# A change to a kernel

A Trainium2 kernel in raw Bass. Each change is traced through the code before it is run; then its result is given, and at the end why.

## The inputs

From the reference program:

~~~python
D_MODEL = 1024
BATCH = 1
SEQ = 256
DEPTH = 4
N_MIXERS = 3
ROPE_THETA = 500000.0
EPS = 1e-6
Q_BLOCK = 128
MASK_VALUE = -1e30
A_HEADS = 8
A_HEAD_DIM = D_MODEL // A_HEADS // 2
A_V_DIM = 2 * A_HEAD_DIM
A_ROT = A_HEAD_DIM // 4
B_HEADS = 16
B_Q_RANK = 384
B_KV_RANK = 256
B_NOPE = 64
B_ROPE = 32
B_V = 64
C_GROUPS = ((128, 1), (512, 4), (2048, 16))
C_HEADS = 16
C_HEAD_DIM = 64
C_ROT = C_HEAD_DIM // 4
C_BLOCK = 64
FFN_DIM = -(-8 * D_MODEL // (3 * 256)) * 256
N_A = (DEPTH + 2) // 3
N_B = (DEPTH + 1) // 3
N_C = DEPTH // 3
DEPTH_2 = 2
POOL_GROUPS = 4
POOL_GROUP_DIM = 64
POOL_WINDOWS = (2, 4, 8, 16)
D_POOL = POOL_GROUPS * POOL_GROUP_DIM
D_CONV = 256
CONV_WIDTH = 31
N_HEADS = 8
N_KV_HEADS = 2
HEAD_DIM = 64
D_ATTN = N_HEADS * HEAD_DIM
D_KV = N_KV_HEADS * HEAD_DIM
IDX_HEADS = 8
IDX_DIM = 64
TOPK_MAX = 256
ROPE_THETA_2 = 10000.0
N_BRANCH = 3
D_IN = sum(IN_SIZES)
D_FF = 2816
FFN_CONV_WIDTH = 3
LN_EPS = 1e-5
DEEPNORM_ALPHA = (2 * DEPTH_2) ** 0.25
def setup_inputs(seed=0):
    out = dict(first_inputs(seed))
    for name, value in second_inputs(seed + 1).items():
        if name != "x":
            out[name + "_2"] = value
    return out
def setup_inputs(seed=0):
    import zlib
    import numpy as np
    out = dict(_drawn_inputs(seed))
    spreads = {}
    factors = {'final_norm': 2.731,
     'a_subln': 2.762,
     'b_q_norm': 8.0,
     'b_kv_norm': 7.553,
     'b_in_2': 5.649,
     'conv_dw_b_2': 8.0,
     'conv_ln_g_2': 8.0,
     'conv_ln_b_2': 21.382,
     'ffn_dw_b_2': 6.285,
     'pool_scale_2': 4.004}
    for name, (base, spread) in spreads.items():
        noise = np.random.default_rng([zlib.crc32(name.encode()), seed]).standard_normal(out[name].shape)
        drawn = base * np.exp(spread * noise) if base else spread * noise
        out[name] = jnp.asarray(drawn.astype(out[name].dtype))
    for name, factor in factors.items():
        out[name] = (out[name] * factor).astype(out[name].dtype)
    return out
~~~

## The kernel

This version passes the check below. Parts that the changes do not touch are left out, as marked.

~~~python
import math
from contextlib import ExitStack
import numpy as np
import concourse.bass as bass
from concourse import mybir
F32 = mybir.dt.float32
F32R = mybir.dt.float32r
I32 = mybir.dt.int32
ALU = mybir.AluOpType
ACT = mybir.ActivationFunctionType
AX = mybir.AxisListType
P = 128
T = 256
NT = T // P
D = 1024
KT = D // P
FFN = 2816
FT = FFN // P
DEPTH, DEPTH_2 = 4, 2
EPS, LN_EPS = 1e-6, 1e-5
ALPHA = (2 * DEPTH_2) ** 0.25
A_HEADS = 8
B_HEADS, B_QR, B_KVR, B_NOPE, B_ROPE, B_V = 16, 384, 256, 64, 32, 64
C_HEADS, C_GROUPS = 16, 3
HD = 64
# ... lines 26 to 30 left out
ROTATED_BEFORE_C = 16
# ... lines 32 to 37 stand in the diff
           for kind, g in [("qk"[z], g) for g in range(C_GROUPS) for z in range(2)] + [("v", g) for g in range(C_GROUPS)]]
# ... lines 39 to 51 left out
A_NORM_AT = {20: (0, 1), 25: (2,), 27: (3,)}
# ... lines 53 to 63 left out
M_UNITS = (["conv_a", "conv_g", "ki", "qi0", "qi1", "vw", "pool", "k", "q0", "q1"] + [("gate", g) for g in range(8)]
           + ["pool_out"] + [("gate", g) for g in range(8, 12)] + ["conv_out"])
# ... lines 66 to 72 stand in the diff
M_CLN_AT = {26: 0, 28: 1, 30: 2, 32: 3}
# ... lines 74 to 81 left out
BANKS = 8
# ... lines 83 to 92 left out
    at, n = {}, 0
    for name, rows in ROWS:
        if name == "ln_in_g_2":
            first, n = n, P
        at[name] = n
# ... lines 98 to 102 left out
ROW, N_FIRST, N_ROWS = row_starts()
ROW_TILES = -(-N_ROWS // P)
class Item:
    def __init__(self, bank, free):
        self.bank, self.free, self.done, self.step_done, self.step_free = bank, free, 0, 0, 0
class Unit:
    def __init__(self, index, loads, span=0, step_done=0):
        self.index, self.loads, self.slot = index, loads, index % SLOTS
        self.span, self.done, self.step_done = span, 0, step_done
    def at(self, i):
        u = Unit(self.index + i * self.span, self.loads)
        u.done = self.done + i * self.step_done
        return u
def build(nc, t, stages=99):
    with ExitStack() as ctx:
        def sb(name, shape, dt=F32, where=None):
            return (where or ctx).enter_context(nc.sbuf_tensor(name, shape, dt))
        def sem(name):
            return ctx.enter_context(nc.semaphore(name))
# ... lines 122 to 125 left out
        hT = sb("hT", [P, KT, T])
        lams = sb("lams", [P, 4])
        h_hi = sb("h_hi", [P, KT, T], F32R)
        h_lo = sb("h_lo", [P, KT, T], F32R)
        sq = sb("sq", [P, KT, T])
        pres = sb("pres", [P, 6 * T])
# ... lines 132 to 134 left out
        ident = sb("ident", [P, P])
        ones = sb("ones", [P, P])
        pcol = sb("pcol", [P, ROW_TILES * P])
        brow = sb("brow", [1, DEPTH_2, 136])
        eps = sb("eps", [P, 4])
        std = sb("std", [P, 16])
        rs = sb("rs", [P, 16])
        std_heads = sb("std_heads", [P, 16])
        rs_heads = sb("rs_heads", [P, 16])
# ... lines 144 to 154 left out
        tiny = idle[:, 3:4]
        banks = [ctx.enter_context(nc.psum_tensor(f"bank{b}", [P, 512], F32)) for b in range(BANKS)]
# ... lines 157 to 180 left out
            Z = sb("Z", [P, 4352], where=area)
# ... lines 182 to 185 left out
        x_t = xT[:].rearrange("p m n -> p (m n)").rearrange("p (t n) -> p t n", t=NT)
        y_g = hT[:].rearrange("p m n -> p (m n)").rearrange("p (t n) -> p t n", t=NT)
        gains = {"sq": sq[:].rearrange("p m n -> p (m n)").rearrange("p (z n) -> p z n", z=2),
# ... lines 189 to 200 stand in the diff
        prow2 = K[:, 2048:2048 + (ROW_TILES - 1) * P].rearrange("p (r n) -> p r n", n=P)
# ... lines 202 to 241 left out
        pe_done = sem("pe_done")
        bank_free = [sem(f"bank_free{b}") for b in range(BANKS)]
# ... lines 244 to 270 left out
        hi_part = sem("hi_part")
# ... lines 272 to 286 stand in the diff
        kr_ready = sem("kr_ready")
# ... lines 288 to 299 left out
        dve_step = sem("dve_step")
# ... lines 301 to 310 left out
        conv_step = sem("conv_step")
# ... lines 312 to 402 left out
        units, items, total = [], {}, [0]
        @block.tensor
        def _(pe):
# ... lines 406 to 408 left out
            def count(s, n=1):
                tally[s.name] = tally.get(s.name, 0) + n
                return tally[s.name]
            def open_item(bank, released=True):
                if uses[bank]:
                    pe.wait_ge(bank_free[bank], uses[bank])
                uses[bank] += released
                return Item(bank, uses[bank])
            def close(ins, *what):
                n_done[0] += 1
                ins.then_inc(pe_done, 1)
                for w in what:
                    w.done = n_done[0]
# ... lines 422 to 436 left out
            def parts(u, width):
                return view(width)(w_hi[u.slot]), view(width)(w_lo[u.slot])
            def product(out, a, b, first, last):
                for n, (x, y) in enumerate(((a[0], b[0]), (a[0], b[1]), (a[1], b[0]))):
                    mm = nc.tensor.matmul(out, x, y, start=(first and n == 0), stop=(last and n == 2),
                                          skip_group_check=True)
                return mm
            def tiles(outs, w, cols, src, k=KT, gate=None, halved=False):
                for j in range(k):
                    if halved and j == k // 2:
                        pe.wait_ge(lo_ready, 1)
                    if gate is not None:
                        pe.wait_ge(h_ready, gate + j + 1)
                    s = [x[:, j, :] for x in src]
                    for m, (o, c) in enumerate(zip(outs, cols)):
                        mm = product(o, [x[:, j, c:c + P] for x in w], s, j == 0 and m == 0, j == k - 1)
                return mm
            def halves(bank):
                return [banks[bank][:, 0:T], banks[bank][:, T:2 * T]]
# ... lines 456 to 540 left out
            def deep(name, l, n_units, src, tag, bank0, ready, looped=False, between=None):
# ... lines 542 to 569 left out
                else:
# ... lines 571 to 591 left out
                    for n in range(9, 11):
                        u = next_unit(deep_loads(name, l, 2 * n))
                        step(u, n, False, n == 10)
# ... lines 595 to 627 stand in the diff
                base = None if src_items else count(h_ready, 4) - 4
# ... lines 629 to 639 left out
            def ffn(name_up, name_down, l, tag, in_tokens=None):
                gate = count(h_ready, KT) - KT
                hid0 = 3 + count(hidden_ready, FT) - FT
# ... lines 643 to 653 stand in the diff
# ... lines 654 to 906 left out
            def attn_c(i):
# ... lines 908 to 910 left out
                S, TT, O = {}, {}, []
# ... lines 912 to 986 left out
# ... lines 987 to 1010 stand in the diff
                ready0 = count(branch_ready, 2) - 2
                it, us, xs = {}, [], []
# ... lines 1013 to 1130 left out
                for n, kind in enumerate(M_UNITS):
                    u = next_unit(loads[kind])
                    us.append(u)
                    if kind == "pool_out":
                        branch(n, kind, (pool_hi, pool_lo), 0)
                        continue
# ... lines 1137 to 1150 stand in the diff
                            mm = nc.tensor.matmul(o, ones[0:1, :], brow[0:1, l, :], start=False, stop=True, skip_group_check=True)
# ... lines 1152 to 1160 stand in the diff
                        between(2 * n + half)
                out, held = [], [next_unit(deep_loads("w_attn_out_2", l, 2 * z)) for z in range(2)]
                for m, z in ((0, 0), (1, 0), (0, 1), (1, 1), (2, 0), (3, 0), (2, 1), (3, 1)):
# ... lines 1164 to 1172 left out
                    if z or m == 3:
                        close(mm, *([out[m]] if z else []), *([held[z]] if m == 3 else []))
# ... lines 1175 to 1181 stand in the diff
                elif kind == "rms":
                    norm[0] = arg
# ... lines 1184 to 1188 left out
                elif kind == "C":
# ... lines 1190 to 1206 stand in the diff
            def load(u, loads):
                for dst, src in loads:
                    sp.dma_start(dst(raw[u.slot]), src).then_inc(landed[u.slot], 16)
            def vector_row(name, l):
# ... lines 1211 to 1218 stand in the diff
                u = units[n]
                if n == SLOTS:
                    for dst, src in ((tab, t["c_tab"]), (rotm, t["c_rotm"][:, 2, :]), (invf, t["c_invf"])):
                        sp.dma_start(dst[:], src).then_inc(consts_landed, 16)
# ... lines 1223 to 1227 left out
                if not u.span:
# ... lines 1229 to 1232 left out
                    else:
                        w = rows_of("a_w_qkv", 0)
                        for a, b, landing in ((0, 4, half_landed), (4, 6, landed[0]), (6, 8, landed[0])):
# ... lines 1236 to 1241 stand in the diff
                            sp.dma_start(gains[where][:, z, :], vector_row(name, l)).then_inc(gains_landed[where], 16)
# ... lines 1243 to 1258 left out
        def _(pool):
# ... lines 1260 to 1268 left out
            def split_hidden():
                def step(j, at, n, i=None):
                    k = tiles_before + n + 1
                    pool.wait_ge(product_ready, k if i is None else i * 3 + k)
                    gp.tensor_copy(hid_hi[:, at], hT[:, j, :]).then_inc(hid_step, 1)
                    pool.wait_ge(hid_step, k if i is None else i * 3 + k)
                    gp.tensor_tensor(hid_lo[:, at], hT[:, j, :], hid_hi[:, at].bitcast(F32),
                                     ALU.subtract).then_inc(hidden_ready, 1)
                for j in range(3):
                    step(j, slice(j * T, (j + 1) * T), j)
                with pool.Fori(1, 7) as i:
# ... lines 1280 to 1292 stand in the diff
                pool.wait_ge(h_ready, added[1])
                gp.tensor_tensor(sq[:, 0:4, :], sq[:, 0:4, :], sq[:, 4:8, :], ALU.add).then_inc(squares_added, 1)
                pool.wait_ge(squares_added, added[2] + 1)
                gp.tensor_tensor(sq[:, 0:2, :], sq[:, 0:2, :], sq[:, 2:4, :], ALU.add).then_inc(squares_added, 1)
                added[2] += 2
            for kind, arg in phases():
# ... lines 1299 to 1322 left out
                            pool.dma_start(poolw[a:a + HD, l, g // 2, a:a + HD], t["pool_w_2"][l, g]).then_inc(poolw_landed, 16)
# ... lines 1324 to 1335 stand in the diff
                    gp.tensor_tensor(conv_h[:, :, PADW:], conv_a[:], conv_y[:], ALU.mult).then_inc(glu_ready, 1)
# ... lines 1337 to 1349 left out
        def _(act):
            tally = {}
            fn = nc.scalar.activation
            def count(s, n=1):
                tally[s.name] = tally.get(s.name, 0) + n
                return tally[s.name]
            def done(x, i=None):
                act.wait_ge(pe_done, x.done if i is None else i * x.step_done + x.done)
            def freed(x):
                act.wait_ge(bank_free[x.bank], x.free)
            def free(ins, x):
                ins.then_inc(bank_free[x.bank], 1)
# ... lines 1362 to 1372 left out
            def refill(u, i=None):
                if i is None and u.index + SLOTS >= total[0]:
                    return
                done(u, i)
                round_unit(u.slot, u.index // SLOTS + 2, i, u.span // SLOTS)
            late = []
# ... lines 1379 to 1386 stand in the diff
                        behind_first()
# ... lines 1388 to 1592 left out
            def attn_c(i):
                us, xs = items[i, "units"], items[i, "x"]
                S, TT, O = items[i, "S"], items[i, "T"], items[i, "O"]
# ... lines 1596 to 1650 left out
            def ffn(tag, before):
                head, body, tail = items[tag, "up"]
                def step(j, n, u, x, i=None):
                    if i is not None or n:
                        refill(u, i)
                    act.wait_ge(bank_free[x.bank], x.free if i is None else i + x.free)
                    fn(pre[j][:, 0:T], pre[j][:, 0:T], ACT.Silu).then_inc(gate_ready, 1)
# ... lines 1658 to 1663 left out
                with act.Fori(1, 7) as i:
                    for j, (u, x) in enumerate(body):
# ... lines 1666 to 1698 stand in the diff
                b0 = ROW["b_in", l]
# ... lines 1700 to 1728 left out
                for t_ in range(2 * len(M_UNITS)):
# ... lines 1730 to 1732 left out
                    if t_ in M_IDX_AT:
                        for hd in (2 * M_IDX_AT[t_], 2 * M_IDX_AT[t_] + 1):
# ... lines 1735 to 1738 left out
# ... lines 1739 to 1745 stand in the diff
                    if M_CLN_AT.get(t_) == 3:
                        at = ROW["conv_ln_b_2"] + 2 * l
                        for m in range(2):
                            act.wait_ge(ln_ready, count(ln_ready))
# ... lines 1750 to 1777 left out
                def round_part(m):
                    act.wait_ge(to_split, count(to_split))
                    nc.scalar.copy(h_hi[:, 2 * m:2 * m + 2, :], hT[:, 2 * m:2 * m + 2, :]).then_inc(hi_part, 1)
                round_part(0)
                round_part(1)
                refill(held[0])
# ... lines 1784 to 1790 stand in the diff
                def step(n, j, u, x, i=None):
# ... lines 1792 to 1805 left out
                with act.Fori(1, 7) as i:
                    for j, (u, x) in enumerate(body):
# ... lines 1808 to 1814 stand in the diff
                if kind == "lambda":
                    act.wait_ge(lam_sums, 1)
                    fn(lame[:], lams[:], ACT.Exp).then_inc(lam_exps, 1)
# ... lines 1818 to 1836 left out
        def _(dve):
# ... lines 1838 to 1841 left out
            def count(s, n=1):
                tally[s.name] = tally.get(s.name, 0) + n
                return tally[s.name]
            def done(x, i=None):
                dve.wait_ge(pe_done, x.done if i is None else i * x.step_done + x.done)
            def freed(x, i=None):
                dve.wait_ge(bank_free[x.bank], x.free if i is None else i * x.step_free + x.free)
            def free(ins, x):
                ins.then_inc(bank_free[x.bank], 1)
            def link(ins, behind=0):
                steps[0] += 1
                ins.then_inc(dve_step, 1)
                if steps[0] > behind:
                    dve.wait_ge(dve_step, steps[0] - behind)
# ... lines 1856 to 1872 left out
            def refill(u, i=None):
                if i is None and u.index + SLOTS >= total[0]:
                    return
                rest(u.slot, u.index + SLOTS + 1, i, u.span)
            late = []
# ... lines 1878 to 1885 stand in the diff
# ... lines 1886 to 1998 left out
            def spread_out(dst, table=None):
# ... lines 2000 to 2006 left out
                freed(b)
# ... lines 2008 to 2021 stand in the diff
# ... lines 2022 to 2208 left out
            def attn_c(i):
                us, xs = items[i, "units"], items[i, "x"]
                S, TT, O = items[i, "S"], items[i, "T"], items[i, "O"]
# ... lines 2212 to 2260 left out
            def ffn(tag, before):
                head, body, tail = items[tag, "up"]
                g0 = count(gate_ready, FT) - FT
                def step(j, n, u, x, i=None):
                    done(x, i)
                    free(v_.tensor_tensor(pre[j].rearrange("p (m n) -> p m n", m=2),
                                          banks[x.bank][:].rearrange("p (m n) -> p m n", m=2),
                                          hT[:, 4, :].unsqueeze(1).to_broadcast([P, 2, T]), ALU.mult), x)
                    if i is not None or n:
                        refill(u, i)
                    k = g0 + n + 1
                    dve.wait_ge(gate_ready, k if i is None else i * 3 + k)
                    k = before + n + 1
                    dve.wait_ge(hidden_ready, k if i is None else i * 3 + k)
                    v_.tensor_tensor(hT[:, j, :], pre[j][:, T:2 * T], pre[j][:, 0:T], ALU.mult).then_inc(product_ready, 1)
# ... lines 2276 to 2280 left out
                with dve.Fori(1, 7) as i:
                    for j, (u, x) in enumerate(body):
# ... lines 2283 to 2348 stand in the diff
                link(v_.memset(pool_u[:, :, 0:PADW], 0.0))
# ... lines 2350 to 2476 left out
                def split(m):
                    dve.wait_ge(hi_part, count(hi_part))
                    s = slice(2 * m, 2 * m + 2)
# ... lines 2480 to 2490 stand in the diff
# ... lines 2491 to 2539 left out
# ... lines 2540 to 2546 stand in the diff
                w = ROW["ffn_dw_w_2"] + l * FCW * 44
# ... lines 2548 to 2580 left out
                for u, x in tail:
# ... lines 2582 to 2588 stand in the diff
# ... lines 2589 to 2647 left out
    for tt in range(NT):
# ... lines 2649 to 2677 left out
~~~

## The check

Each version is built for the chip and then run in the instruction-level simulator with its race detector on. The run must end, and the outputs must be finite and agree with the reference within bounds. A version can fail by a data race, a semaphore race, a deadlock, NaN or inf, wrong values, a read of memory that it has not written, or a refusal by the build. The simulator fills memory that was never written with NaN and refuses most reads of bytes that still belong to an earlier tile.

## Change 1, to the kernel above

~~~diff
--- before.py
+++ after.py
@@ -32,6 +32,7 @@
 ADDED_BY_DVE = ((0, "attn_norm", 0), (1, "attn_norm", KT))
 ANGLES_IN = 2
 WARM = 8, 10
+SPLIT_UNITS = 3
 SWAP_8 = [*range(8, 16), *range(8), *range(16, 32)]
 SWAP_16 = [*range(16, 32), *range(16)]
 C_UNITS = [(quad, kind, g) for quad in range(4)
@@ -66,7 +67,6 @@
 M_TURNED = ("ki", "qi0", "qi1", "k", "q0", "q1")
 M_ROT_AT = {6: 0, 8: 1, 10: 2, 16: 3, 18: 4, 20: 5}
 M_IDX_AT = {11 + 2 * p: p for p in range(4)}
-M_RESIDUAL = 3
 M_TAPS = {**{t: 5 for t in range(4, 11)}, **{t: 2 for t in range(11, 20)}, **{t: 3 for t in range(20, 23)}}
 M_POOLS, M_POOLMIX, M_POOLSPLIT = 15, 22, 23
 M_SEARCH = range(22, 31)
@@ -189,12 +189,13 @@
                  "Z": Z[:, 0:2048].rearrange("p (z n) -> p z n", z=2)}
         final_gain = rots[:, 0:D]
         squared = [pres[:, 0:D], rots[:, 0:D]]
-        final_squared_at = [pres[:, 512 * q:512 * q + 512] for q in range(3)] + [hT[:, 6:8, :].rearrange("p m n -> p (m n)")]
-        sums_t, nmean, final_total, final_rs = (std_heads[:, a:b] for a, b in ((0, 4), (4, 6), (6, 8), (8, 10)))
-        final_squared, final_std = rs_heads[:, 0:4], rs_heads[:, 4:6]
+        final_squared_at = [pres[:, 512 * q:512 * q + 512] for q in (0, 1, 2, 0)]
+        sums_t, nmean, final_total, final_bias = (std_heads[:, a:b] for a, b in ((0, 4), (4, 6), (6, 8), (8, 10)))
+        final_squared = rs_heads[:, 0:4]
         cmask = V[:, 3072:4096]
         xrows = Q[:, 0:2048].rearrange("p (t n) -> p t n", t=NT)
         hflat = hT[:].rearrange("p m n -> p (m n)")
+        held_rows = hflat[:, 0:2 * T].rearrange("p (t n) -> p t n", t=NT)
         pre = [pres[:, 2 * T * i:2 * T * (i + 1)] for i in range(3)]
         rot = [rots[:, 2 * T * i:2 * T * (i + 1)] for i in range(2)]
         prow1 = hflat[:, 0:P]
@@ -272,15 +273,12 @@
         h_ready = sem("h_ready")
         centred = sem("centred")
         ln_ready = sem("ln_ready")
+        gained = sem("gained")
         y_ready = sem("y_ready")
         gains_landed = {"sq": sem("gains_landed_sq"), "Z": sem("gains_landed_z")}
         final_squares = sem("final_squares")
-        final_totals = sem("final_totals")
-        final_deviation = sem("final_deviation")
         ln_squares = sem("ln_squares")
         ln_deviation = sem("ln_deviation")
-        residual_scaled = sem("residual_scaled")
-        residual_ready = sem("residual_ready")
         out_ready = sem("out_ready")
         rot_ready = sem("rot_ready")
         swapped = sem("swapped")
@@ -595,33 +593,71 @@
                         tail.append(u)
                 items[tag] = out
                 items[tag, "units"] = head, loop, tail
+            norm_at = [0]
+            def turn_rows(at, tt):
+                xs = []
+                for j in range(2):
+                    pe.wait_ge(y_ready, count(y_ready))
+                    x = open_item(at + j, released=False)
+                    for k in range(4):
+                        mm = nc.tensor.transpose(banks[at + j][:, k * P:(k + 1) * P],
+                                                 x_t[:, tt, (4 * j + k) * P:(4 * j + k + 1) * P], ident[:])
+                    close(mm, x)
+                    xs.append(x)
+                items["rows", norm_at[0], tt] = xs
+            def first_by_tokens(u, gate, at):
+                w, held = parts(u, 256), []
+                for tt in range(NT):
+                    if tt:
+                        turn_rows(at, tt)
+                    x = open_item(at + 2 + tt)
+                    for k in range(KT):
+                        if k % 2 == 0:
+                            pe.wait_ge(h_ready, gate + (KT * tt + k) // 2 + 1)
+                        mm = product(banks[x.bank][:, 0:256], [y[:, k, tt * P:(tt + 1) * P] for y in h],
+                                     [y[:, k, :] for y in w], k == 0, k == KT - 1)
+                    close(mm, x, *([u] if tt else []))
+                    held.append(x)
+                items["held", norm_at[0]] = held
+                norm_at[0] += 1
+            def turn_held(x):
+                for tt, held in enumerate(items["held", norm_at[0] - 1]):
+                    pe.wait_ge(bank_free[held.bank], held.free)
+                    for m in range(2):
+                        mm = nc.tensor.transpose(banks[x.bank][:, m * T + tt * P:m * T + (tt + 1) * P],
+                                                 held_rows[:, tt, m * P:(m + 1) * P], ident[:])
+                close(mm, x)
             def deep_tokens(name, l, n_units, src, tag, bank0, ready, begun=()):
                 us, out = [], list(begun)
-                def step(u, n, last):
+                turned = name != "w_down_2" or l < DEPTH_2 - 1
+                def step(u, n, tt, last):
                     w = parts(u, 1024)
-                    for tt in range(NT):
-                        for half in range(2):
-                            if len(out) < 2 * tt + half + 1:
-                                out.append(open_item(bank0 + 2 * tt + half))
-                                fresh = True
-                            else:
-                                fresh = False
-                            x = out[2 * tt + half]
-                            for j in range(2):
-                                mm = product(banks[x.bank][:], [y[:, (2 * n + j) * T + tt * P:(2 * n + j) * T + (tt + 1) * P] for y in src],
-                                             [y[:, j, 512 * half:512 * half + 512] for y in w], fresh and j == 0, last and j == 1)
-                            if last:
-                                close(mm, x, *([u] if tt + half == 2 else []))
+                    for half in range(2):
+                        if len(out) < 2 * tt + half + 1:
+                            out.append(open_item(bank0 + 2 * tt + half))
+                            fresh = True
+                        else:
+                            fresh = False
+                        x = out[2 * tt + half]
+                        for j in range(2):
+                            mm = product(banks[x.bank][:], [y[:, (2 * n + j) * T + tt * P:(2 * n + j) * T + (tt + 1) * P] for y in src],
+                                         [y[:, j, 512 * half:512 * half + 512] for y in w], fresh and j == 0, last and j == 1)
+                        if last:
+                            close(mm, x, *([u] if tt + half == 2 else []))
                     return mm
-                def at(k, tt):
-                    return slice(k * T + tt * P, k * T + (tt + 1) * P)
                 for n in range(n_units):
                     u = next_unit(deep_loads(name, l, 2 * n))
                     ready(n, None)
-                    mm = step(u, n, n == n_units - 1)
+                    mm = step(u, n, 0, n == n_units - 1)
+                    if n < n_units - SPLIT_UNITS:
+                        close(step(u, n, 1, False), u)
+                    us.append(u)
+                for n in range(n_units - SPLIT_UNITS, n_units):
+                    mm = step(us[n], n, 1, n == n_units - 1)
                     if n < n_units - 1:
-                        close(mm, u)
-                    us.append(u)
+                        close(mm, us[n])
+                    if turned and n == n_units - 2:
+                        turn_rows(4 - bank0, 0)
                 items[tag] = out
                 items[tag, "units"] = us, [], []
             def wo(name, l, tag, bank0, src_items=None, src=h, between=None):
@@ -643,11 +679,18 @@
                 head, body = [], []
                 for j in range(3):
                     u = next_unit(gate_loads(name_up, l, j * P))
+                    if j == 0 and in_tokens == "plain":
+                        first_by_tokens(u, gate, 0)
+                        head.append((u, None))
+                        continue
                     x = open_item(4 + j)
                     if j == 0:
                         close(tiles(halves(x.bank), parts(u, 256), (0, P), h, gate=gate), x, u)
                     else:
                         tiles([halves(x.bank)[0]], parts(u, 256), (0,), h)
+                        if j == 1 and in_tokens == "plain":
+                            head[0] = head[0][0], open_item(4)
+                            turn_held(head[0][1])
                         if j == 2:
                             norm_spread()
                         close(tiles([halves(x.bank)[1]], parts(u, 256), (P,), h), x, u)
@@ -987,24 +1030,6 @@
                 items[i, "units"], items[i, "x"] = us, xs
                 items[i, "S"], items[i, "T"], items[i, "O"] = S, TT, O
                 wo("c_w_o", 0, (i, "wo"), 0, O, (o_hi, o_lo), lambda n, half: between(C_WO + 2 * n + half))
-            def ln(tag, source, last):
-                xs = []
-                if not last:
-                    at = 4 - source[0].bank
-                    for tt in range(NT):
-                        for j in range(4):
-                            if tt == 0:
-                                xs.append(open_item(at + j))
-                            if j % 2 == 0:
-                                pe.wait_ge(y_ready, count(y_ready))
-                            for kk in range(2):
-                                k = 2 * j + kk
-                                mm = nc.tensor.transpose(banks[at + j][:, kk * T + tt * P:kk * T + (tt + 1) * P],
-                                                         x_t[:, tt, k * P:(k + 1) * P], ident[:])
-                            if tt:
-                                close(mm, xs[j])
-                    count(ln_ready, KT // 2)
-                items[tag] = xs
             def mix(l):
                 gate = count(h_ready, KT) - KT
                 rot0 = count(rot_ready, 6) - 6
@@ -1137,14 +1162,18 @@
                     if kind == "conv_out":
                         branch(n, kind, (conv_hi, conv_lo), 4)
                         continue
+                    if n == 0:
+                        first_by_tokens(u, gate, 4)
+                        continue
                     w = parts(u, 256)
                     x = open_item(n % 2)
                     if kind in M_TURNED:
                         x.pre = M_TURNED.index(kind) % 3
                     it[kind] = x
-                    if n == 0:
-                        close(tiles(halves(x.bank), w, (0, P), h, gate=gate), x, u)
                     for half in range(2):
+                        if (n, half) == (1, 1):
+                            it[M_UNITS[0]] = open_item(0)
+                            turn_held(it[M_UNITS[0]])
                         if kind == "vw":
                             o = banks[x.bank][:, half * 136:(half + 1) * 136]
                             token_major(o, w, slice(0, 136), half, last=False)
@@ -1152,9 +1181,9 @@
                         elif kind == "ki":
                             if half:
                                 mm = tiles([halves(x.bank)[0]], w, (0,), h)
-                        elif n:
+                        else:
                             mm = tiles([halves(x.bank)[half]], w, ((HD if kind == "k" else P) * half,), h)
-                        if half and n:
+                        if half:
                             close(mm, x, u)
                         if kind == "vw":
                             it["v"] = x
@@ -1175,7 +1204,6 @@
                 it.update(units=us, rot=rr, idx=idx, S=S, T=TT, O=O, cln=cln, attn_out=out, held=held)
                 wo("w_o_2", l, (("m", l), "wo"), 4)
                 items["m", l] = it
-            last_add = [None]
             for kind, arg in phases():
                 if kind == "start":
                     start()
@@ -1190,17 +1218,12 @@
                     attn_c(arg)
                 elif kind == "ffn":
                     ffn("f_w_gu", "f_w_out", arg, ("ffn", arg), "begun" if arg == DEPTH - 1 else None)
-                    last_add[0] = (("ffn", arg), "down")
                 elif kind == "rows2":
                     rows2()
-                elif kind in ("ln", "ln_last"):
-                    ln(arg, items[last_add[0]], kind == "ln_last")
                 elif kind == "mix":
                     mix(arg)
-                    last_add[0] = (("m", arg), "wo")
                 elif kind == "ffn2":
                     ffn("w_up_2", "w_down_2", arg, ("ffn2", arg), "plain")
-                    last_add[0] = (("ffn2", arg), "down")
         @block.sync
         def _(sp):
             sp.dma_start(xrows, t["x"][0].rearrange("(t p) n -> p t n", p=P)).then_inc(x_landed, 16)
@@ -1211,8 +1234,8 @@
                 return (t[name].unsqueeze(0) if l is None else t[name][l:l + 1, :]).to_broadcast([P, D])
             gains_at = {items[("ffn", DEPTH - 1), "up"][2][0][0].index: ("sq", "ln_in_g_2", "ln_in_b_2", None)}
             for l in range(DEPTH_2):
-                head, body, tail = items[("ffn2", l), "up"]
-                gains_at[head[0][0].index] = "Z", "ln1_g_2", "ln1_b_2", l
+                tail = items[("ffn2", l), "up"][2]
+                gains_at[items[(("m", l), "wo"), "units"][0][3].index] = "Z", "ln1_g_2", "ln1_b_2", l
                 gains_at[tail[0][0].index] = "sq", "ln2_g_2", "ln2_b_2", l
             n = 0
             while n < len(units):
@@ -1236,6 +1259,9 @@
                             sp.dma_start(view(256)(raw[0])[:, a:b, :], w[:, a:b, 0:256]).then_inc(landing, 16)
                     if u.index in gains_at:
                         where, g, b, l = gains_at[u.index]
+                        if where == "Z":
+                            sp.wait_ge(conv_step, l + 1)
+                            sp.wait_ge(pe_done, items["m", l]["O"][1].done)
                         if l is None:
                             sp.dma_start(final_gain, vector_row("final_norm", None)).then_inc(gains_landed[where], 16)
                         for z, name in enumerate((g, b)):
@@ -1280,13 +1306,6 @@
                     for j in range(3):
                         step(j, bass.ds(i * (3 * T) + j * T, T), j, i)
                 step(0, slice(21 * T, 22 * T), 21)
-            def residual(l):
-                pool.wait_ge(pe_done, items["ln1_g_2", "ln1_b_2", KT * l][3].done)
-                pool.wait_ge(gains_landed["Z"], 32 * (l + 1))
-                g, b = (gains["Z"][:, z, :].unsqueeze(1).to_broadcast([P, NT, D]) for z in range(2))
-                gp.tensor_tensor(x_t[:], x_t[:], g, ALU.mult).then_inc(residual_scaled, 1)
-                pool.wait_ge(residual_scaled, l + 1)
-                gp.tensor_tensor(x_t[:], x_t[:], b, ALU.add).then_inc(residual_ready, 1)
             added = [0, 0, 0]
             def add_squares():
                 pool.wait_ge(squares_ready, added[0])
@@ -1324,12 +1343,10 @@
                 if kind in ("ffn", "ffn2"):
                     split_hidden()
                     tiles_before += FT
-                    if kind == "ffn2":
-                        residual(arg)
                 if kind == "mix":
                     l = arg
                     if l:
-                        pool.wait_ge(residual_ready, 2 * l)
+                        pool.wait_ge(y_ready, 8 * l)
                     gp.memset(conv_h[:, :, 0:PADW], 0.0)
                     x = items["m", l]["conv_g"]
                     pool.wait_ge(bank_free[x.bank], x.free)
@@ -1379,8 +1396,8 @@
             def refills(tag, hold=False, behind_first=None):
                 head, loop, tail = items[tag, "units"]
                 if hold:
-                    late.append((tail or head)[-1])
-                    head, tail = (head, tail[:-1]) if tail else (head[:-1], tail)
+                    late.extend((tail or head)[-hold:])
+                    head, tail = (head, tail[:-hold]) if tail else (head[:-hold], tail)
                 for u in head:
                     refill(u)
                     if behind_first and u is head[0]:
@@ -1666,33 +1683,54 @@
                         step(j, j, u, x, i)
                 for u, x in tail:
                     step(0, FT - 1, u, x)
-                refills((tag, "down"), True, second if tag[1] == ANGLES_IN else None)
+                refills((tag, "down"), SPLIT_UNITS if tag[1] == DEPTH - 1 else 1, second if tag[1] == ANGLES_IN else None)
+            norms = [0]
             def ln(tag, source, last):
-                if tag[0] == "ln_in_g_2":
-                    for q, x in enumerate(source):
-                        done(x)
-                        fn(final_squared_at[q], banks[x.bank][:], ACT.Square, accum_out=final_squared[:, q:q + 1]).then_inc(final_squares, 1)
-                        if q % 2:
-                            act.wait_ge(final_totals, q // 2 + 1)
-                            fn(final_std[:, q // 2:q // 2 + 1], final_total[:, q // 2:q // 2 + 1], ACT.Sqrt, scale=1.0 / D,
-                               bias=eps[:, 0:1]).then_inc(final_deviation, 1)
-                else:
-                    fn(tiny[:], eps[:, 0:1], ACT.Sqrt)
-                for tt in range(NT):
+                k = norms[0]
+                norms[0] += 1
+                folded = tag[0] == "ln_in_g_2"
+                def deviation_of(tt):
+                    if folded:
+                        for q in (2 * tt, 2 * tt + 1):
+                            done(source[q])
+                            fn(final_squared_at[q], banks[source[q].bank][:], ACT.Square,
+                               accum_out=final_squared[:, q:q + 1]).then_inc(final_squares, 1)
                     act.wait_ge(centred, count(centred))
                     fn(squared[tt], x_t[:, tt, :], ACT.Square, bias=nmean[:, tt:tt + 1],
                        accum_out=std[:, tt:tt + 1]).then_inc(ln_squares, 1)
                     act.wait_ge(ln_squares, count(ln_squares))
-                    fn(std[:, 2 + tt:3 + tt], std[:, tt:tt + 1], ACT.Sqrt, scale=1.0 / D, bias=eps[:, 1:2]).then_inc(ln_deviation, 1)
-                if not last:
-                    for k in range(KT):
-                        if k % 2:
-                            freed(items[tag][k // 2])
-                        else:
-                            act.wait_ge(ln_ready, count(ln_ready))
-                        nc.scalar.copy(h_hi[:, k, :], hT[:, k, :]).then_inc(hi_part, 1)
-                if late:
-                    refill(late.pop())
+                    if folded:
+                        freed(source[2 * tt + 1])
+                    fn(std[:, 2 + tt:3 + tt], std[:, tt:tt + 1], ACT.Sqrt, scale=1.0 / D,
+                       bias=final_bias[:, tt:tt + 1] if folded else eps[:, 1:2]).then_inc(ln_deviation, 1)
+                def round_rows(tt):
+                    for j in range(4):
+                        x = items["rows", k, tt][j // 2]
+                        if j % 2 == 0:
+                            done(x)
+                        nc.scalar.copy(h_hi[:, 2 * j:2 * j + 2, tt * P:(tt + 1) * P],
+                                       banks[x.bank][:, j % 2 * T:(j % 2 + 1) * T].rearrange("p (m n) -> p m n", n=P)).then_inc(hi_part, 1)
+                def hold_rows(tt):
+                    x = items["held", k][tt]
+                    done(x)
+                    free(nc.scalar.copy(held_rows[:, tt, :], banks[x.bank][:, 0:T]), x)
+                fn(tiny[:], eps[:, 0:1], ACT.Sqrt)
+                if last:
+                    late.clear()
+                    deviation_of(0)
+                    deviation_of(1)
+                    return
+                a, b, c = late
+                late.clear()
+                deviation_of(0)
+                refill(a)
+                round_rows(0)
+                refill(b)
+                deviation_of(1)
+                hold_rows(0)
+                round_rows(1)
+                refill(c)
+                hold_rows(1)
             def mix(l):
                 it = items["m", l]
                 us, S, TT, O, held = (it[name] for name in ("units", "S", "T", "O", "held"))
@@ -1739,7 +1777,6 @@
                             free(fn(relu[hd % 2], banks[s.bank][:], ACT.Relu, scale=HD ** -0.5), s)
                     if M_CLN_AT.get(t_) == 1:
                         act.wait_ge(centred, count(centred))
-                        act.wait_ge(residual_ready, 2 * l + 1)
                         fn(sq[:, 0:2, :], conv_y[:], ACT.Square).then_inc(squares_ready, 1)
                     if M_CLN_AT.get(t_) == 2:
                         deviation(it["cln"][2], ((0, 2, 256),), 1)
@@ -1784,7 +1821,7 @@
                 round_part(2)
                 round_part(3)
                 refill(held[1])
-                refills((("m", l), "wo"), True)
+                refills((("m", l), "wo"), SPLIT_UNITS)
             def ffn2(tag, l, before):
                 head, body, tail = items[tag, "up"]
                 w, b = ROW["ffn_dw_w_2"] + l * FCW * 44 + 2 * 44, ROW["ffn_dw_b_2"] + l * 44
@@ -1808,7 +1845,7 @@
                         step(j, j, u, x, i)
                 for u, x in tail:
                     step(FT - 1, 0, u, x)
-                refills((tag, "down"), True)
+                refills((tag, "down"), SPLIT_UNITS)
             source = [items["start"][0]]
             n_ffn = 0
             for kind, arg in phases():
@@ -1878,8 +1915,8 @@
             def refills(tag, hold=False, behind_first=None):
                 head, loop, tail = items[tag, "units"]
                 if hold:
-                    late.append((tail or head)[-1])
-                    head, tail = (head, tail[:-1]) if tail else (head[:-1], tail)
+                    late.extend((tail or head)[-hold:])
+                    head, tail = (head, tail[:-hold]) if tail else (head[:-hold], tail)
                 for u in head:
                     refill(u)
                     if behind_first and u is head[0]:
@@ -2008,14 +2045,13 @@
             def add_tokens(q):
                 x, tt, half = source[0][q], q // 2, slice(512 * (q % 2), 512 * (q % 2) + 512)
                 total = sums_t[:, q:q + 1]
+                done(x)
                 if source[1] is None:
-                    ins = v_.scalar_tensor_tensor(x_t[:, tt, half], banks[x.bank][:], final_rs[:, tt:tt + 1], final_gain[:, half],
-                                                  ALU.mult, ALU.mult, accum_out=total)
+                    link(v_.scalar_tensor_tensor(x_t[:, tt, half], banks[x.bank][:], 1.0, final_gain[:, half],
+                                                 ALU.mult, ALU.mult, accum_out=total), 1 - q % 2)
                 else:
-                    done(x)
-                    ins = v_.scalar_tensor_tensor(x_t[:, tt, half], x_t[:, tt, half], source[1], banks[x.bank][:],
-                                                  ALU.mult, ALU.add, accum_out=total)
-                free(ins, x)
+                    free(v_.scalar_tensor_tensor(x_t[:, tt, half], x_t[:, tt, half], source[1], banks[x.bank][:],
+                                                 ALU.mult, ALU.add, accum_out=total), x)
                 return x
             def rotate(n, x, r, dst, cos, sin, i=None, lo=0, hi=P, tiles=2, ready=rot_ready):
                 w = tiles * T
@@ -2283,66 +2319,69 @@
                         step(j, j, u, x, i)
                 for u, x in tail:
                     step(0, FT - 1, u, x)
-                refills((tag, "down"), True, second if tag[1] == ANGLES_IN else None)
+                refills((tag, "down"), SPLIT_UNITS if tag[1] == DEPTH - 1 else 1, second if tag[1] == ANGLES_IN else None)
                 source[:] = items[tag, "down"], None
+            norms = [0]
             def ln(tag, last):
-                if tag[0] == "ln_in_g_2":
+                n = norms[0]
+                norms[0] += 1
+                folded = tag[0] == "ln_in_g_2"
+                if folded:
+                    where = "sq"
                     dve.wait_ge(gains_landed["sq"], 48)
+                elif tag[0] == "ln1_g_2":
+                    where = "Z"
+                    dve.wait_ge(gains_landed["Z"], 32 * (n + 1) // 2)
                 else:
-                    dve.wait_ge(residual_ready, count(residual_ready))
-                for tt in range(NT):
-                    if tag[0] == "ln_in_g_2":
-                        dve.wait_ge(final_squares, 2 * tt + 2)
-                        v_.tensor_tensor(final_total[:, tt:tt + 1], final_squared[:, 2 * tt:2 * tt + 1],
-                                         final_squared[:, 2 * tt + 1:2 * tt + 2], ALU.add).then_inc(final_totals, 1)
-                        dve.wait_ge(final_deviation, tt + 1)
-                        link(v_.reciprocal(final_rs[:, tt:tt + 1], final_std[:, tt:tt + 1]))
-                    for half in range(2):
-                        x = add_tokens(2 * tt + half)
-                    freed(x)
+                    where = "sq"
+                    dve.wait_ge(gains_landed["sq"], 48 + 16 * n)
+                def scale_rows(tt):
+                    xs = [add_tokens(2 * tt + half) for half in range(2)]
+                    if not folded:
+                        freed(xs[1])
                     v_.tensor_scalar(nmean[:, tt:tt + 1], sums_t[:, 2 * tt:2 * tt + 1], sums_t[:, 2 * tt + 1:2 * tt + 2], -1.0 / D,
                                      ALU.add, ALU.mult).then_inc(centred, 1)
-                    mean_at = count(centred)
-                    if last:
-                        dve.wait_ge(centred, mean_at)
-                        for half in range(2):
-                            c = slice(512 * half, 512 * half + 512)
-                            v_.scalar_tensor_tensor(y_g[:, tt, c], x_t[:, tt, c], nmean[:, tt:tt + 1], gains["sq"][:, 0, c],
-                                                    ALU.add, ALU.mult).then_inc(y_ready, 1)
-                for tt in range(NT):
+                    dve.wait_ge(centred, count(centred))
+                    for half in range(2):
+                        c = slice(512 * half, 512 * half + 512)
+                        v_.scalar_tensor_tensor(y_g[:, tt, c], x_t[:, tt, c], nmean[:, tt:tt + 1], gains[where][:, 0, c],
+                                                ALU.add, ALU.mult).then_inc(gained, 1)
+                        if folded and half == 0:
+                            dve.wait_ge(final_squares, 2 * tt + 2)
+                            free(v_.tensor_tensor(final_total[:, tt:tt + 1], final_squared[:, 2 * tt:2 * tt + 1],
+                                                  final_squared[:, 2 * tt + 1:2 * tt + 2], ALU.add), xs[0])
+                            freed(xs[0])
+                            free(v_.tensor_scalar(final_bias[:, tt:tt + 1], final_total[:, tt:tt + 1], LN_EPS / D, LN_EPS * EPS,
+                                                  ALU.mult, ALU.add), xs[1])
                     dve.wait_ge(ln_deviation, count(ln_deviation))
                     link(v_.reciprocal(rs[:, tt:tt + 1], std[:, 2 + tt:3 + tt]))
                     for half in range(2):
                         c = slice(512 * half, 512 * half + 512)
-                        if last:
-                            dve.wait_ge(y_ready, count(y_ready))
-                            v_.scalar_tensor_tensor(x_t[:, tt, c], y_g[:, tt, c], rs[:, tt:tt + 1], gains["sq"][:, 1, c],
-                                                    ALU.mult, ALU.add).then_inc(out_ready, 1)
-                        else:
-                            v_.tensor_scalar(x_t[:, tt, c], x_t[:, tt, c], nmean[:, tt:tt + 1], rs[:, tt:tt + 1],
-                                             ALU.add, ALU.mult).then_inc(y_ready, 1)
-                            count(y_ready)
-                if not last:
-                    at, ab = ROW[tag[0]] + tag[2], ROW[tag[1]] + tag[2]
-                    count(ln_ready, KT // 2)
-                    for k in range(KT + 2):
-                        if k < KT:
-                            x = items[tag][k // 2]
-                            if k % 2 == 0:
-                                done(x)
-                            ins = v_.tensor_scalar(hT[:, k, :], banks[x.bank][:, (k % 2) * T:(k % 2 + 1) * T],
-                                                   pcol[:, at + k:at + k + 1], pcol[:, ab + k:ab + k + 1], ALU.mult, ALU.add)
-                            if k % 2:
-                                free(ins, x)
-                            else:
-                                ins.then_inc(ln_ready, 1)
-                        if k >= 2:
-                            dve.wait_ge(hi_part, count(hi_part))
-                            v_.tensor_tensor(h_lo[:, k - 2, :], hT[:, k - 2, :], h_hi[:, k - 2, :].bitcast(F32),
-                                             ALU.subtract).then_inc(h_ready, 1)
-                source[0] = None
-                if late:
-                    refill(late.pop())
+                        dve.wait_ge(gained, count(gained))
+                        v_.scalar_tensor_tensor(x_t[:, tt, c], y_g[:, tt, c], rs[:, tt:tt + 1], gains[where][:, 1, c],
+                                                ALU.mult, ALU.add).then_inc(out_ready if last else y_ready, 1)
+                def rest_rows(tt):
+                    for j in range(4):
+                        x = items["rows", n, tt][j // 2]
+                        dve.wait_ge(hi_part, count(hi_part))
+                        at = slice(2 * j, 2 * j + 2), slice(tt * P, (tt + 1) * P)
+                        v_.tensor_tensor(h_lo[:, at[0], at[1]],
+                                         banks[x.bank][:, j % 2 * T:(j % 2 + 1) * T].rearrange("p (m n) -> p m n", n=P),
+                                         h_hi[:, at[0], at[1]].bitcast(F32), ALU.subtract).then_inc(h_ready, 1)
+                if last:
+                    late.clear()
+                    scale_rows(0)
+                    scale_rows(1)
+                    return
+                a, b, c = late
+                late.clear()
+                scale_rows(0)
+                refill(a)
+                rest_rows(0)
+                scale_rows(1)
+                rest_rows(1)
+                refill(b)
+                refill(c)
             def mix(l):
                 it = items["m", l]
                 us = it["units"]
@@ -2480,11 +2519,6 @@
                     v_.tensor_tensor(h_lo[:, s, :], hT[:, s, :], h_hi[:, s, :].bitcast(F32), ALU.subtract).then_inc(h_ready, 1)
                 for t_ in range(2 * len(M_UNITS)):
                     n, half = t_ // 2, t_ % 2
-                    if t_ == M_RESIDUAL:
-                        dve.wait_ge(gains_landed["sq"], 48 + 32 * l)
-                        g, b = (gains["sq"][:, z, :].unsqueeze(1).to_broadcast([P, NT, D]) for z in range(2))
-                        link(v_.tensor_tensor(x_t[:], x_t[:], g, ALU.mult))
-                        v_.tensor_tensor(x_t[:], x_t[:], b, ALU.add).then_inc(residual_ready, 1)
                     if t_ in M_ROT_AT:
                         k = M_ROT_AT[t_]
                         rotate(k, it[M_TURNED[k]], it["rot"][k], dsts[k], tabd[:, 0, :], tabd[:, 1, :], tiles=2 if k else 1)
@@ -2540,7 +2574,7 @@
                 split(2)
                 split(3)
                 refill(held[1])
-                refills((("m", l), "wo"), True)
+                refills((("m", l), "wo"), SPLIT_UNITS)
                 source[:] = items[("m", l), "wo"], ALPHA
             def ffn2(tag, l, before):
                 head, body, tail = items[tag, "up"]
@@ -2582,7 +2616,7 @@
                     step(FT - 1, 0, u, x)
                 make(0, FT - 1, None)
                 steps[0] += 44
-                refills((tag, "down"), True)
+                refills((tag, "down"), SPLIT_UNITS)
                 source[:] = items[tag, "down"], ALPHA
             n_ffn = 0
             for kind, arg in phases():
~~~

### Trace

1. The diff in order.
- `SPLIT_UNITS = 3` added, `M_RESIDUAL` dropped.
- `final_squared_at` becomes pres blocks 0, 1, 2, 0; `final_bias` takes std_heads 8:10; `held_rows` is hT columns 0:512.
- Semaphore `gained` added; `final_totals`, `final_deviation`, `residual_scaled` and `residual_ready` removed.
- PE: `turn_rows`, `first_by_tokens`, `turn_held`; `deep_tokens` splits its last three units by token tile; the first unit of ffn2 and of mix runs token-major; PE `ln` removed.
- SP: Z gains move to the fourth `w_o_2` unit, behind two waits.
- Pool: `residual` removed; memset of `conv_h` waits `y_ready`.
- ACT and DVE: new `ln`; three units held back; residual waits removed.

2. `deep_tokens`, w_o_2, four units. n=0 runs tt=0, tt=1 and closes. n=1..3 run only tt=0; at n=3 `last` closes out[0], out[1]. The tail runs tt=1 for n=1 (close), n=2 (close, then `turn_rows(4 - bank0, 0)`), n=3, whose `tt + half == 2` closes us[3]. `len(out) < 2 * tt + half + 1` appends in order 0, 1, 2, 3, since n=0 covers both tiles. With 11 units, n=0..7 run both and 8..10 are split.

3. Could the early transposes deadlock? PE waits `y_ready` after us[2]. DVE `scale_rows(0)` needs out[0], out[1], already closed, and ACT `deviation_of(0)` needs `centred`. ACT `refill(a)` needs us[1], closed before the wait. PE then runs us[3]; `scale_rows(1)` needs that. ACT `refill(b)` needs us[2]; its raw data need an SP load, not a DVE refill of the same round as far as printed. DVE reaches `rest_rows(0)` after `refill(a)`, which ACT has rounded. No cycle shows.

4. Counts per norm. `y_ready`: four increments, PE waits two per tile. `hi_part`: 4 + 4 by ACT, eight waits in DVE. `h_ready`: 4 + 4; PE waits gate+1..+4 at tt=0 and gate+5..+8 at tt=1, matching KT = 8. `gained`: waits 1, 2, then 3, 4. `centred`, `ln_squares` and `ln_deviation` stay at two. The `ln_ready` tallies go with their increments on PE, ACT and DVE. These agree.

5. Gains. Norm n runs 0 to 4. Z waits: n=1 gives 32·2//2 = 32, n=3 gives 64. sq waits: n=0 is 48 (three DMAs), n=2 is 80, n=4 is 112. Each equals all DMAs issued on that semaphore so far, so no wait is met by a partial mix.

6. Are Z gains loaded over live mix data? SP waits `conv_step` at l+1 and O[1] on PE. What else shares that area is left out, as are most `conv_step` increments. For deadlock: units behind w_o_2[3] are ffn2 units, not needed before O. In the other direction pool waits `y_ready >= 8` for l=1; ln_in gives 4 and ln1 of layer 0 gives 8, whose last increment follows the last read of Z gains.

7. Rows in banks. `turn_rows` opens with `released=False`, so no later wait protects the bank by `bank_free`. Does tt=1 overwrite rows still being read? `first_by_tokens` at tt=0, k=6 waits gate+4, the last DVE read, and each of these followed ACT's `hi_part`. The second pair is covered by gate+8. Banks: w_o_2 in 4..7 gives rows in 0, 1 and held in 2, 3; w_down_2 is followed by rows at 4, 5 and held at 6, 7 if its bank0 is 0. The bank argument of the down calls is not printed, but `first_by_tokens(u, gate, 4)` fits it.

8. hT. y_g[:, 0] covers hT columns 0:1024, and `held_rows` covers 0:512. `hold_rows(0)` waits the held matmul, which follows h_ready of tile 0, after DVE read y_g tile 0. `hold_rows(1)` is later still. `turn_held` waits the ACT frees. Its layout m·T + tt·P equals the former halves, and `open_item(0)` / `open_item(4)` come before its writes. ACT and Pool consume conv_a after that close.

9. Folded norm. x_t = bank × gain without the RMS factor. The exact identity needs eps/r² = LN_EPS·(sumsq/D + EPS); the code has scale `LN_EPS / D` and addend `LN_EPS * EPS`. ACT's Sqrt uses it as bias after `freed(source[2 * tt + 1])`, freed by the instruction that writes it. `link(..., 1 - q % 2)` waits for both sums before nmean. Values agree.

10. Scratch overlap: q=3 writes pres 0:512, already used by q=0 and squared[0]. All are ACT's discarded outputs in one FIFO. squared[1] overwrites `final_gain` only after the second `centred`, which follows both gain reads.

11. PSUM reads. Old folded code had DVE wait `final_squares` before touching the bank. Now `add_tokens` waits only `done(x)`, as does ACT's Square on the same bank. Likewise `rest_rows` j=0 reads columns 0:256 while ACT's j=1 copy reads 256:512 of that bank. Is this a conflict? The Trainium skill's PSUM page says ScalarE and VectorE reads of one bank and quadrant at once collide in hardware, reads against reads included. No line orders these two pairs. Both are reads, however, so no byte changes under either; whether the detector counts two reads is the open point. The frees are placed after both readers (`final_squares` wait, then `free`), so no PE write can meet them.

12. Removed waits. ACT's Square into sq in mix lost `residual_ready`; its `centred` wait follows DVE's earlier gain reads, in DVE's strict FIFO. Pool no longer touches x_t. `a, b, c = late` needs exactly three: the last ffn, each w_o_2 and the non-final ffn2 hold `SPLIT_UNITS`; an earlier single hold must have been popped in left-out code. The last norm clears the list.

13. Operands: scalar_tensor_tensor with one PSUM input and a 1.0 immediate, tensor_tensor with PSUM and SBUF, ACT copies from PSUM; each has at most one PSUM tensor. Shapes [P, 2, 128] match on both sides.

14. Weighing: counts, banks and algebra close. The riskiest access is the simultaneous ACT and DVE reading of one bank; reuse after it is closed by the `h_ready` waits and the `free` lines, but the overlap itself is not. Second is the Z load over left-out mix buffers. The forecast is a pass, with an unordered PSUM bank access as the likeliest failure.

Verdict before the run: it passes the check (chance of passing: 64 in 100).

### Result

The version failed with a data race.

~~~text
PsumBankConflict: PSUM bank conflict (core 0): Activation READ(bank0) and the earlier DVE READ(bank0) both use PSUM bank 0, partitions 0-31, and nothing orders them: the earlier instruction is DVE instruction #1113 and engine Activation is only synchronized with DVE instructions through #1112.
Prior Instruction I-19549 : DVE TensorScalarPtr wait:S[pe_done]>=459 out=[dt.float32@xT_set:[[2048, 128], [1, 512]], dt.float32@std_heads_set:[[16, 128], [1, 1]]] in=[dt.float32@bank0_set:[[512, 128], [1, 512]], 1, dt.float32@rots_set:[[1024, 128], [1, 512]]] op0=AluOpType.mult reverse0=False op1=AluOpType.mult reverse1=False apply_transpose=False is_tensor_scalar_addr=False is_scalar_tensor_tensor=True is_tensor_tensor_scan=False negate_second_output=False  update:S[dve_step]++1
Current Instruction I-16634 : ACT Activation wait:S[pe_done]>=459 out=[dt.float32@pres_set:[[1536, 128], [1, 512]], dt.float32@rs_heads_set:[[16, 128], [1, 1]]] in=[dt.float32@bank0_set:[[512, 128], [1, 512]], 0, 1, 0] func=ActivationFunctionType.Square  update:S[final_squares]++1
~~~

## Trying a fix

Step 11 found it: DVE #1113 is `add_tokens` reading bank0 after only `pe_done` 459; ACT's `Square` reads it likewise. DVE must wait for `final_squares` per bank. Step 11's second pair, `rest_rows` beside `round_rows`, needs both copies of a bank counted on `hi_part` first.

~~~diff
--- before.py
+++ after.py
@@ -2048,4 +2048,5 @@
                 done(x)
                 if source[1] is None:
+                    dve.wait_ge(final_squares, q + 1)
                     link(v_.scalar_tensor_tensor(x_t[:, tt, half], banks[x.bank][:], 1.0, final_gain[:, half],
                                                  ALU.mult, ALU.mult, accum_out=total), 1 - q % 2)
@@ -2364,5 +2365,6 @@
                     for j in range(4):
                         x = items["rows", n, tt][j // 2]
-                        dve.wait_ge(hi_part, count(hi_part))
+                        if j % 2 == 0:
+                            dve.wait_ge(hi_part, count(hi_part, 2))
                         at = slice(2 * j, 2 * j + 2), slice(tt * P, (tt + 1) * P)
                         v_.tensor_tensor(h_lo[:, at[0], at[1]],
~~~

ACT issues both squares of a tile before waiting for `centred`, and both copies of a row bank without waiting for DVE, so neither new wait closes a cycle. The `hi_part` tally stays eight per norm, and the next pair of copies uses the other bank. The main risk is a fault hidden behind this one, above all the Z gains loaded over mix buffers whose lines are left out. A pass is somewhat likelier than not. Chance of passing: 66 in 100.

The patched version passed the check.

The pass confirms the two waits together and shows no fault in the Z loads; neither hunk was tested alone, and the patched version was not run on a chip. The patch cures the fault. It gives up VectorE reading a bank before ScalarE's square, and the j=0 subtraction beside ScalarE's j=1 copy. "stays eight per norm" is false for the last norm, which returns before `rest_rows` and has none.

## Why change 1 failed

The Trainium skill's PSUM page gives the rule: ScalarE and VectorE may not access one bank and quadrant at once, reads against reads included. Before the change, DVE waited for both Squares of a tile and then for `final_deviation` ahead of its first bank read. The change takes the row scale out of the bank read and folds it into the bias of ScalarE's `Sqrt`. That dropped the wait for `final_deviation` and left the wait for `final_squares` behind both bank reads of the tile. The page reports that such overlapping reads on a chip raise `PSUM_COLLISION` and mostly return wrong data.

The trace in hindsight. Step 11 found the exact pair, stated that no line orders it, and cited the read-against-read rule. It then discounted the pair, leaving open only whether the detector counts two reads: "Both are reads, however, so no byte changes under either". The readers themselves collide, so unchanged bytes in the bank do not make the pair safe. Step 14 still forecast a pass, although it left the overlap open and named an unordered PSUM bank access as the likeliest failure.

Step 11's second pair breaks the same rule by the printed lines, though the message does not name it. The patched version orders it as well.

Step 10 closed scratch reuse on "one FIFO". That gives issue order; the ScalarE page says back-to-back ACTIVATEs overlap. In the failing version `squared[0]` rewrites the columns of the first two Squares with no wait for them. In the patched version ACT's `centred` wait supplies one, since DVE has by then waited for both Squares. No run shows a fault there, and no printed line reads what these Squares write to the scratch, so step 10's word "discarded" holds.

To carry over. When a change lets two engines use one PSUM bank and quadrant after only the wait for TensorE's result, look for a wait that orders the two accesses, also where they touch different columns. Two engines' reads of one PSUM bank and quadrant that nothing orders conflict just as a read and a write do.
